# A change to a kernel

A Trainium2 kernel in raw Bass. Each change is traced through the code before it is run; then its result is given, and at the end why.

## The inputs

From the reference program:

~~~python
D_MODEL = 1024
BATCH = 1
SEQ = 256
DEPTH = 1
MIX_WIDTH = D_MODEL
POOL_WIDTH = MIX_WIDTH // 2
POOL_WINDOWS = (2, 4, 8, 16)
N_POOL_GROUPS = len(POOL_WINDOWS)
POOL_GROUP_WIDTH = POOL_WIDTH // N_POOL_GROUPS
ATTN_WIDTH = MIX_WIDTH - POOL_WIDTH
HEAD_DIM = 64
N_HEADS = ATTN_WIDTH // HEAD_DIM
IN_WIDTH = POOL_WIDTH + 3 * ATTN_WIDTH + N_HEADS
D_FF = 4 * D_MODEL
BLOCK_Q = 128
LN_EPS = 1e-5
NEG_INF = -1e30
ALPHA = float((2.0 * DEPTH) ** 0.25)
BETA = float((8.0 * DEPTH) ** -0.25)
DEPTH_2 = 2
N_MIXERS = 4
EPS = 1e-6
D_FF_2 = 2816
REL_BUCKETS = 32
REL_MAX_DIST = 2048
REL_HEADS = 8
A_HEADS = 8
A_HEAD_DIM = D_MODEL // A_HEADS
IDX_HEADS = 8
IDX_DIM = 64
TOPK_MAX = 256
Q_BLOCK = 128
A_SPLITS = (D_MODEL, 2 * D_MODEL, 3 * D_MODEL,
            3 * D_MODEL + IDX_HEADS * IDX_DIM,
            3 * D_MODEL + IDX_HEADS * IDX_DIM + IDX_DIM)
A_IN = 3 * D_MODEL + IDX_HEADS * IDX_DIM + IDX_DIM + IDX_HEADS
B_CHUNK = 128
B_HALF = 3 * D_MODEL
B_GROUPS = 8
def setup_inputs(seed=0):
    out = dict(first_inputs(seed))
    for name, value in second_inputs(seed + 1).items():
        if name != "x":
            out[name + "_2"] = value
    return out
def setup_inputs(seed=0):
    import zlib
    import numpy as np
    out = dict(_drawn_inputs(seed))
    spreads = {}
    factors = {'b_b_in_2': 3.995, 'b_ln_g_2': 3.398, 'b_ln_b_2': 8.0, 'b_b_sp_2': 3.303}
    for name, (base, spread) in spreads.items():
        noise = np.random.default_rng([zlib.crc32(name.encode()), seed]).standard_normal(out[name].shape)
        drawn = base * np.exp(spread * noise) if base else spread * noise
        out[name] = __import__('jax').numpy.asarray(drawn.astype(out[name].dtype))
    for name, factor in factors.items():
        out[name] = (out[name] * factor).astype(out[name].dtype)
    return out
~~~

## The kernel

This version passes the check below. Parts that the changes do not touch are left out, as marked.

~~~python
from collections import namedtuple
from contextlib import ExitStack
import numpy as np
import concourse.bass as bass
from concourse import mybir
F32 = mybir.dt.float32
F32R = mybir.dt.float32r
ACT = mybir.ActivationFunctionType
ALU = mybir.AluOpType
AX_X = mybir.AxisListType.X
P = 128
SEQ = 256
TT = SEQ // P
D = 1024
KD = D // P
N = 512
SLAB = 2048
RAW = 3
RING = 6
VW = 1024
VRING = 3
WIDTH = 512
HEADS = 8
DH1, DH2 = 64, 128
DI = 64
DFF1, DFF2, HALF_B = 4096, 2816, 3072
GROUP_B = HALF_B // 8
# ... lines 28 to 33 left out
DISTS = 384
# ... lines 35 to 55 left out
class Splits:
    def __init__(self, one, total):
        self.next, self.one, self.total = 0, one, total
    def upto(self, end):
        while self.next < min(end, self.total):
            self.one(self.next)
            self.next += 1
# ... lines 63 to 65 left out
Unit = namedtuple("Unit", "kind m i last to factor wait")
def fused_shape(first, end, chunks, tiles):
    rows = tiles // 2
    s = 2 + rows
    period = 2 if s == 3 else 3
    return Fused(
        chunks=chunks, tiles=tiles, rows=rows, s=s, lead=RING - s, period=period,
        slabs=s * period, loads=16 * s * period // RAW,
        start=first + 2 + RING - s,
        up=[first] + [first + 2 + s * c for c in range(chunks)],
        down=[first + 4 + s * c for c in range(chunks - 1)] + [end - rows])
def build(nc, dr):
    with ExitStack() as ctx:
# ... lines 79 to 84 left out
        def stage(name, signals, first=0, count=0):
            return namedtuple(name, "first end " + signals)(
                first, first + count, *[sem(f"{name}_{s}") for s in signals.split()])
# ... lines 88 to 121 left out
        vector_step, stored = sem("vector_step"), sem("stored")
        LAYER = "var_ready eps_added rstd_ready"
        FUSED = "unit_ready gate_ready hid_ready hl_hi hl_ready tp_ready ht_ready acc_ready"
        PROJ = "unit_ready evac"
        ATT = ("sc_ready bias_ready p_ready tp_ready pt_ready pv_ready att_ready "
# ... lines 127 to 130 left out
        def norm_stage(i, split_to=0):
            return Norm(TT * max(i - 1, 0), 2 * TT * i, split_to, *norm_sems)
# ... lines 133 to 136 left out
        w_in = stage("w_in", PROJ, **slabs(9))
        gates = stage("gates", "z_ready abs_ready exp_ready ln_ready cf_ready nc_hi nc_ready cq_ready")
        pool = stage("pool", "d_ready d_copied y_ready y_scaled hi_ready xt_ready")
        att1 = stage("att1", ATT)
        w_out = stage("w_out", "acc_ready", **slabs(4))
# ... lines 142 to 145 left out
        a_in = stage("a_in", PROJ, **slabs(15))
        idx = stage("idx", "rel_ready relu_ready rel_used sel_ready")
        att2 = stage("att2", ATT)
        a_out = stage("a_out", "acc_ready", **slabs(4))
# ... lines 150 to 155 left out
        SLABS = at[0]
        f_mlp = fused_shape(mlp.first, mlp.end, DFF1 // 512, 4)
        f_mix = fused_shape(mixb.first, mixb.end, HALF_B // 512, 4)
        f_ffa, f_ffb, f_ffc, f_ffd = (fused_shape(s.first, s.end, DFF2 // 256, 2) for s in (ffa, ffb, ffc, ffd))
        n0, n1, n2, n3, n4, n5, n6, n7 = (norm_stage(i, end) for i, end in enumerate(
            (f_mlp.start, f_ffa.start, ffa.end + RING, f_ffb.start, f_ffc.start, ffc.end + RING,
             f_ffd.start, 0)))
        def unit_list(stg, parts):
            out, m, ready = [], stg.first, 0
            for kind, dest, step, factor in parts:
                for i in range(1 if kind == "wide" else 2):
                    last = kind == "wide" or i == 1
                    ready += not last
                    out.append(Unit(
                        kind=kind, m=m, i=i, last=last, to=dest + i * step, factor=factor,
                        wait=(slab_used, m + (1 if kind == "wide" else 2)) if last
                        else (stg.unit_ready, ready)))
                m += 1 if kind == "wide" else 2
            assert m == stg.end
            return out
        IN_UNITS = unit_list(w_in, [("tokens", V1, N, None), ("wide", 0, 0, None), ("turned", QT1, N, DH1 ** -0.5),
                                    ("turned", KT1, N, None), ("tokens", U1, N, None)])
        A_UNITS = unit_list(a_in, [("tokens", V2, D, None), ("wide", 0, 0, None), ("turned", -1, N, None),
                                   ("turned", QT2, N, None), ("turned", QT2 + D, N, None),
# ... lines 180 to 185 stand in the diff
        SELECT_AFTER = {6: (0, 0), 7: (0, 1), 10: (1, 0), 11: (1, 1)}
        GROUPS = [(t, hh) for t in range(TT) for hh in range(2)]
# ... lines 188 to 200 left out
        def xn_tile(t):
            return hid[:, :] if t == 0 else hlf[:, 1, :]
        def acc_done(eng, src, t):
            if t == 0:
                eng.wait_ge(src.acc_ready, 1)
            else:
                eng.wait_ge(slab_used, src.end)
        def unit_done(eng, stg, f, c, t, i):
            if t == 0:
                eng.wait_ge(stg.unit_ready, c + 1 + i * f.period)
# ... lines 211 to 223 stand in the diff
        @block.sync
        def _(sp):
            def load(m, i=0):
                if m >= RAW:
                    sp.wait_ge(lo_done, m - RAW + 1 + i * RAW)
                sp.dma_start(raw[:, m % RAW, :], dr["slabs"][m + i * RAW]).then_inc(raw_loaded[m % RAW], 16)
            for m in range(RAW):
                load(m)
            rounds = (SLABS - RAW) // RAW
            with sp.Fori(0, rounds) as i:
                for m in range(RAW, 2 * RAW):
                    load(m, i)
# ... lines 236 to 244 stand in the diff
                if free is not None:
                    pq.wait_ge(free, count)
                src = dr["vectors"][v]
# ... lines 248 to 250 left out
            def power(n, value, eps, t, ready, base=0, to=LRSTD):
                pq.wait_ge(ready, base + t + 1)
                nc.gpsimd.tensor_scalar(st[:, VAR + t:VAR + t + 1], st[:, value:value + 1], eps, None,
                                        ALU.add).then_inc(n.eps_added, 1)
                pq.wait_ge(n.eps_added, base + t + 1)
                nc.gpsimd.tensor_tensor(st[:, to + t:to + t + 1], st[:, VAR + t:VAR + t + 1],
                                        st[:, HALF:HALF + 1], ALU.pow).then_inc(n.rstd_ready, 1)
            def rms(n):
                for t in range(TT):
                    power(n, SQ + t, EPS, t, n.sq_ready, n.tiles, RSTD)
            pq.dma_start(idf[:, :], dr["identity"]).then_inc(const_loaded, 16)
            pq.dma_start(causal[:, :], dr["causal"]).then_inc(const_loaded, 16)
            for place, name in ((reg[0:BUCKETS, BUCK:BUCK + DISTS], "buckets"),
# ... lines 264 to 268 left out
                pq.dma_start(place, dr[name]).then_inc(small_loaded, 16)
# ... lines 270 to 276 left out
            pq.dma_start(dr["table"], reg[0:HEADS, TABLE:TABLE + DISTS]).then_inc(table_stored, 16)
            pq.wait_ge(pool.d_ready, 2)
            for t in range(TT):
                pq.dma_start(h[:, t, :], dr["x"][t * P:(t + 1) * P, :]).then_inc(h_loaded, 16)
# ... lines 281 to 304 left out
            pq.dma_start(reg[:, WSP:WSP + 8 * P], dr["w_sp"]).then_inc(wsp_loaded, 16)
# ... lines 306 to 326 left out
        def _(act):
            def hi(m, f=None, i=0):
                act.wait_ge(raw_loaded[m % RAW], 16 * (m // RAW + 1) + (i * f.loads if f else 0))
                if m >= RING:
                    act.wait_ge(slab_used, m - RING + 1 + (i * f.slabs if f else 0))
                nc.scalar.activation(whi[:, m % RING, :], raw[:, m % RAW, :], ACT.Copy).then_inc(hi_done, 1)
            splits = Splits(hi, SLABS)
# ... lines 334 to 337 left out
            def square(n, t):
                act.wait_ge(n.sum_ready, n.tiles + t + 1)
# ... lines 340 to 342 left out
            def norm(n, squares=True, first=False):
                for t in range(TT):
                    if first:
                        square(n, t)
                    for j in range(2):
                        tp_to_xt(n.tp_ready, n.halves + 2 * t + j, 4 * j, t, n.hi_ready)
                    if squares and not first:
                        square(n, t)
                    if t == 0:
                        splits.upto(min(splits.next + 1, n.split_to))
            def fused(stg, f, gate, width):
                def hidden_hi(c, t, i):
                    act.wait_ge(stg.hid_ready, 2 * c + t + 1 + i * 2 * f.period)
                    if c > 0:
                        act.wait_ge(stg.tp_ready, f.rows * (2 * c + t - 1) + i * 2 * f.rows * f.period)
                    nc.scalar.activation(hl[:, t, 0, 0:width], hid[:, t * N:t * N + width], ACT.Copy)\
                      .then_inc(stg.hl_hi, 1)
                def turned(c, t, i):
                    for j in range(f.rows):
                        g = f.rows * (2 * c + t) + j
                        act.wait_ge(stg.tp_ready, g + 1 + i * 2 * f.rows * f.period)
                        nc.scalar.activation(ht[:, t, :, 2 * j:2 * j + 2, :],
                                             tp[:, g % 2, :].rearrange("p (i q n) -> p i q n", i=2, q=2),
# ... lines 366 to 378 stand in the diff
                splits.upto(f.start)
                gate(0, 0, 0)
                hidden_hi(0, 0, 0)
                gate(0, 1, 0)
# ... lines 383 to 389 stand in the diff
                def gate(c, t, i):
                    unit_done(act, stg, f, c, t, i)
                    if c == 0:
                        act.wait_ge(n.rstd_ready, n.tiles + t + 1)
                    nc.scalar.activation(hid[:, t * N:t * N + 256], mm[:, t, 0:256], ACT.Silu,
                                         scale=st[:, RSTD + t:RSTD + t + 1])\
                      .then_inc(stg.gate_ready, 1)
                return gate
            def relu_gate(c, t, i):
                unit_done(act, mlp, f_mlp, c, t, i)
                if c > 0:
                    act.wait_ge(mlp.hl_ready, 2 * c + t - 1 + i * 2 * f_mlp.period)
                nc.scalar.activation(hid[:, t * N:(t + 1) * N], mm[:, t, :], ACT.Relu)\
                  .then_inc(mlp.gate_ready, 1)
            def gelu_gate(c, t, i):
                act.wait_ge(mixb.unit_taken, 2 * c + t + 1 + i * 2 * f_mix.period)
                nc.scalar.activation(hid[:, t * N:(t + 1) * N], hid[:, t * N:(t + 1) * N],
                                     ACT.Gelu_apprx_tanh).then_inc(mixb.gate_ready, 1)
            def attention(a, tiles, base, end, between):
                def exps(g):
                    act.wait_ge(a.bias_ready, g + 1)
                    if g >= 2:
                        act.wait_ge(a.tp_ready, key_blocks(g))
                    keys = P * (GROUPS[g][0] + 1)
                    s = scores_of(g)
                    for i in range(4):
                        n, r = NEG + 4 * (g % 2) + i, RS + 4 * g + i
                        ins = nc.scalar.activation(
                            hid[:, place_of(g) + i * keys:place_of(g) + (i + 1) * keys],
                            s[:, i, :], ACT.Exp, bias=st[:, n:n + 1],
                            accum_out=st[:, r:r + 1])
                    ins.then_inc(a.p_ready, 1)
                def turned(g):
                    if g >= 2:
                        act.wait_ge(a.pv_ready, g)
                    for kb in range(GROUPS[g][0] + 1):
                        n = key_blocks(g) + kb
                        act.wait_ge(a.tp_ready, n + 1)
                        nc.scalar.activation(ptf[:, place_of(g) + kb * N:place_of(g) + (kb + 1) * N],
                                             tp[:, n % 2, :], ACT.Copy).then_inc(a.pt_ready, 1)
                def to_xt(t):
                    for j in range(tiles // 4):
# ... lines 432 to 445 stand in the diff
                act.dma_start(hlf[:, j, :], dr["x_turned"][:, j, :]).then_inc(x_loaded[j], 16)
            for j in range(2):
# ... lines 448 to 450 left out
                splits.upto(j + 1)
            splits.upto(4)
            act.wait_ge(const_loaded, 32)
            nc.scalar.activation(idr[:, :], idf[:, :], ACT.Copy).then_inc(idr_ready, 1)
            for n, u in enumerate(IN_UNITS):
# ... lines 456 to 467 left out
            def pooled():
# ... lines 469 to 494 left out
            for n, u in enumerate(B_UNITS):
                splits.upto(u.m + RING)
                v = reg[:, u.to:u.to + N]
                act.wait_ge(b_in.evac, n + 1)
# ... lines 499 to 505 left out
        def _(dve):
# ... lines 507 to 511 left out
            def lo(m, f=None, i=0):
                dve.wait_ge(hi_done, m + 1 + (i * f.slabs if f else 0))
                nc.vector.tensor_tensor(wlo[:, m % RING, :], raw[:, m % RAW, :], whi[:, m % RING, :],
                                        ALU.subtract).then_inc(lo_done, 1)
            splits = Splits(lo, SLABS)
# ... lines 517 to 549 left out
            def rms(n, t, v):
                vec_wait(v)
                dve.wait_ge(n.rstd_ready, n.tiles + t + 1)
                for j in range(2):
                    nc.vector.scalar_tensor_tensor(xn_tile(t)[:, j * N:(j + 1) * N], half(t, j),
                                                   st[:, RSTD + t:RSTD + t + 1], vec_of(v, N, j * N),
                                                   ALU.mult, ALU.mult).then_inc(n.xn_ready, 1)
            def gained(n, t, j, v):
                nc.vector.tensor_tensor(xn_tile(t)[:, j * N:(j + 1) * N], half(t, j), vec_of(v, N, j * N),
                                        ALU.mult).then_inc(n.xn_ready, 1)
            def add_acc(n, src, t, factor, v=None):
# ... lines 561 to 570 left out
                if v is not None:
                    dve.wait_ge(n.sum_ready, n.tiles + t + 1)
                    gained(n, t, 1, v)
            def to_xt(n, t):
                for j in range(2):
                    tp_to_xt(n.hi_ready, n.halves + 2 * t + j, 4 * j, t, n.xt_ready)
            def norm(n, src, factor, v, first=False):
                for t in range(TT):
                    if first:
# ... lines 580 to 584 left out
            def fused(stg, f, unit, width):
                def hidden_lo(c, t, i):
                    dve.wait_ge(stg.hl_hi, 2 * c + t + 1 + i * 2 * f.period)
                    nc.vector.tensor_tensor(hl[:, t, 1, 0:width], hid[:, t * N:t * N + width],
# ... lines 589 to 612 stand in the diff
                    dve.wait_ge(stg.gate_ready, 2 * c + t + 1 + i * 2 * f.period)
                    x = hid[:, t * N:t * N + 256]
                    nc.vector.scalar_tensor_tensor(x, mm[:, t, 256:512], st[:, RSTD + t:RSTD + t + 1], x,
                                                   ALU.mult, ALU.mult).then_inc(stg.hid_ready, 1)
                return unit
            def squared_unit(c, t, i):
                dve.wait_ge(mlp.gate_ready, 2 * c + t + 1 + i * 2 * f_mlp.period)
# ... lines 620 to 622 left out
            def mixed_unit(c, t, i):
# ... lines 624 to 642 left out
                if c + 1 < f_mix.chunks:
                    normalize_v(c + 1, t)
            def normalize_v(c, t):
# ... lines 646 to 650 left out
                step(nc.vector.scalar_tensor_tensor(x, x, st[:, MV + 2 * t:MV + 2 * t + 1],
                                                    vec_of(v, N, (c % 2) * N), ALU.subtract, ALU.mult))
# ... lines 653 to 659 stand in the diff
                    s = scores_of(g)
                    post(g, s)
                    if g >= 2:
                        dve.wait_ge(a.p_ready, g - 1)
                    mx, neg = st[:, MX:MX + 4], st[:, NEG + 4 * (g % 2):NEG + 4 * (g % 2) + 4]
                    step(nc.vector.tensor_reduce(mx, s, AX_X, ALU.max))
                    if a is att1:
                        cq = st[:, CQ + 8 * t + 4 * hh:CQ + 8 * t + 4 * hh + 4]
                        step(nc.vector.tensor_tensor(mx, mx, cq, ALU.add))
                        nc.vector.tensor_tensor(neg, cq, mx, ALU.subtract).then_inc(a.bias_ready, 1)
                    else:
                        nc.vector.tensor_scalar(neg, mx, -1.0, None, ALU.mult).then_inc(a.bias_ready, 1)
                def scaled(g):
                    dve.wait_ge(a.pv_ready, g + 1)
                    r = RS + 4 * g
                    step(nc.vector.reciprocal(st[:, REC:REC + 4], st[:, r:r + 4]))
                    if g == 2:
                        dve.wait_ge(a.xtp_ready, tiles // 4)
                    hh = GROUPS[g][1]
                    nc.vector.tensor_tensor(by_head(att[:, hh * 4 * width:(hh + 1) * 4 * width]),
                                            by_head(mm[:, g % 2, 0:4 * width]),
                                            spread(st[:, REC:REC + 4], [[1, 4], [0, width]]), ALU.mult)\
                      .then_inc(a.att_ready, 1)
                    dve.wait_ge(a.att_ready, g + 1)
                def turned(t):
                    for j in range(tiles // 4):
                        tp_to_xt(a.hi_ready, tiles // 4 * t + j, base + 4 * j, t, a.xt_ready)
                maxima(0)
                maxima(1)
                between()
# ... lines 690 to 700 stand in the diff
                dve.wait_ge(*u.wait)
                if u.kind == "wide" and stg is w_in:
                    nc.vector.tensor_scalar(reg[0:HEADS, GZ:GZ + SEQ], mm[0:HEADS, n % 2, 0:SEQ],
                                            st[0:HEADS, BF:BF + 1], None, ALU.add).then_inc(gates.z_ready, 1)
                    return
                if u.kind == "wide":
                    nc.vector.tensor_copy(reg[:, KI:KI + SEQ], mm[:, n % 2, 0:SEQ])
                    nc.vector.tensor_scalar(st[:, WI:WI + 16], mm[:, n % 2, SEQ:SEQ + 16],
                                            HEADS ** -0.5, None, ALU.mult).then_inc(stg.evac, 1)
                    return
                to = hid[:, u.i * N:(u.i + 1) * N] if u.to < N and u.kind == "turned" and u is not None \
                    and stg is a_in and u.m == A_UNITS[QI_UNIT].m else reg[:, u.to:u.to + N]
                if u.factor is None:
                    ins = nc.vector.tensor_copy(to, mm[:, n % 2, :])
                else:
                    ins = nc.vector.tensor_scalar(to, mm[:, n % 2, :], u.factor, None, ALU.mult)
                ins.then_inc(stg.evac, 1)
            for j in range(2):
# ... lines 719 to 722 left out
                  .then_inc(x_lo, 1)
                splits.upto(j + 1)
# ... lines 725 to 732 stand in the diff
                    dve.wait_ge(gates.ln_ready, 1)
                    step(nc.vector.scalar_tensor_tensor(z, z, 0.0, e, ALU.min, ALU.subtract))
# ... lines 735 to 748 left out
            def mask_diagonal(g, s):
# ... lines 750 to 752 left out
            def pooled():
                evacuate(w_in, len(IN_UNITS) - 1, IN_UNITS[-1])
# ... lines 755 to 764 left out
                          .then_inc(pool.y_scaled, 1)
                dve.wait_ge(pool.hi_ready, 1)
# ... lines 767 to 773 stand in the diff
                to_xt(n0, t)
            fused(mlp, f_mlp, squared_unit, N)
            for t in range(TT):
                layer(l1, mlp, t, 2).then_inc(n1.sum_ready, 1)
                dve.wait_ge(n1.sum_ready, n1.tiles + t + 1)
# ... lines 779 to 783 left out
            norm(n2, ffa, 0.5, 5, first=True)
            def index(g):
                t, hh = GROUPS[g]
                keys = P * (t + 1)
                score = reg[:, SCORE:SCORE + keys]
                dve.wait_ge(idx.relu_ready, g + 1)
                for i in range(4):
                    rel = hlf[:, g % 2, i * keys:(i + 1) * keys]
                    w = WI + 8 * t + 4 * hh + i
                    if hh == 0 and i == 0:
                        step(nc.vector.tensor_scalar(score, rel, st[:, w:w + 1], 0.0, ALU.mult, ALU.add))
                    elif i < 3:
                        step(nc.vector.scalar_tensor_tensor(score, rel, st[:, w:w + 1], score,
                                                            ALU.mult, ALU.add))
                    else:
                        nc.vector.scalar_tensor_tensor(score, rel, st[:, w:w + 1], score, ALU.mult, ALU.add)\
                          .then_inc(idx.rel_used, 1)
                        dve.wait_ge(idx.rel_used, g + 1)
            def select(t, part):
                keys = P * (t + 1)
                score, sel = reg[:, SCORE:SCORE + keys], reg[:, SEL + t * SEQ:SEL + t * SEQ + keys]
# ... lines 805 to 807 left out
                for r in range(TOPK // 16):
                    step(nc.vector.max(out=st[:, TOP:TOP + 8], in_=score))
                    step(nc.vector.match_replace(out=score, in_to_replace=st[:, TOP:TOP + 8],
                                                 in_values=score, imm_value=TAKEN))
                if part == 0:
                    return
# ... lines 814 to 822 stand in the diff
                    select(*SELECT_AFTER[n])
            dve.wait_ge(bias_loaded, 16)
            def bias_and_select(g, s):
                t, hh = GROUPS[g]
                keys = P * (t + 1)
                bias = htf[:, :].rearrange("p (i n) -> p i n", i=HEADS)[:, 4 * hh:4 * hh + 4, SEQ - keys:SEQ]
                step(nc.vector.scalar_tensor_tensor(s, s, DH2 ** -0.5, bias, ALU.mult, ALU.add))
# ... lines 830 to 836 stand in the diff
            fused(ffc, f_ffc, gated_unit(ffc, f_ffc), 256)
            norm(n5, ffc, 0.5, 8)
            def stats(n):
                u = B_UNITS[n]
                dve.wait_ge(b_in.gelu_ready, n + 1)
# ... lines 842 to 848 stand in the diff
                    dve.wait_ge(n5.rstd_ready, n5.tiles + n + 1)
                nc.vector.scalar_tensor_tensor(reg[:, u.to:u.to + N], mm[:, n % 2, :],
# ... lines 851 to 856 stand in the diff
            for t in range(TT):
                nc.vector.bn_aggr(st[:, MV + 2 * t:MV + 2 * t + 2],
# ... lines 859 to 862 left out
            fused(ffd, f_ffd, gated_unit(ffd, f_ffd), 256)
            for t in range(TT):
                add_acc(n7, ffd, t, 0.5)
                rms(n7, t, 22)
        @block.tensor
        def _(pe):
            def product(out, a, b, first, last):
                nc.tensor.matmul(out, a[0], b[0], start=first, stop=False)
                nc.tensor.matmul(out, a[0], b[1], start=False, stop=False)
                return nc.tensor.matmul(out, a[1], b[0], start=False, stop=last)
# ... lines 873 to 893 left out
            def project(stg, n, u, between=None):
                if n >= 2:
                    if stg is not w_in or n - 2 < GATE_UNIT:
                        pe.wait_ge(stg.evac, n - 1)
                    elif n - 2 == GATE_UNIT:
                        pe.wait_ge(gates.z_ready, 1)
                    else:
                        pe.wait_ge(stg.evac, n - 2)
                if u.kind == "tokens":
                    token_unit(n % 2, u.m, u.i, u.last, stg.unit_ready, between=between)
                elif u.kind == "turned":
                    for j in range(2):
                        for k in range(KD):
                            if k % 4 == 0:
                                pe.wait_ge(lo_done, u.m + k // 4 + 1)
                            ins = product(mm[:, n % 2, j * SEQ:(j + 1) * SEQ],
                                          col(u.m + k // 4, k % 4, (2 * u.i + j) * P, P), x_all(k),
                                          k == 0, k == KD - 1)
                            if u.last and j == 1 and k % 4 == 3:
                                ins.then_inc(slab_used, 1)
                    if not u.last:
                        ins.then_inc(stg.unit_ready, 1)
                else:
                    pe.wait_ge(lo_done, u.m + 1)
                    for k in range(KD):
                        ins = product(mm[:, n % 2, 0:SEQ], wide(u.m, k, 0, P), x_all(k), k == 0, k == KD - 1)
                    if stg is a_in:
                        for t in range(TT):
                            for k in range(KD):
                                ins = product(mm[:, n % 2, SEQ + 8 * t:SEQ + 8 * t + 8], x_tile(k, t),
                                              wide(u.m, k, P, 8), k == 0, k == KD - 1)
                    ins.then_inc(slab_used, 1)
# ... lines 926 to 938 left out
            def turn_norm(n, t, src=None):
                src = xn_tile(t) if src is None else src
                for j in range(2):
                    g = 2 * t + j
                    pe.wait_ge(n.xn_ready, n.halves + g + 1)
                    if g >= 2:
                        pe.wait_ge(n.xt_ready, n.halves + g - 1)
                    for k in range(4):
                        ins = nc.tensor.transpose(tp[:, g % 2, k * P:(k + 1) * P],
                                                  src[:, (4 * j + k) * P:(4 * j + k + 1) * P], idf[:, :])
                    ins.then_inc(n.tp_ready, 1)
            def fused(stg, f, norm, following=None, source=None, spatial=None, at=4):
                def up(c, t, i, between=None):
                    if c > 0 and spatial is None:
                        pe.wait_ge(stg.hid_ready, 2 * c + t - 1 + i * 2 * f.period)
# ... lines 954 to 959 left out
                def turn(c, t, i):
                    pe.wait_ge(stg.hl_ready, 2 * c + t + 1 + i * 2 * f.period)
                    for j in range(f.rows):
                        g = f.rows * (2 * c + t) + j
                        if g >= 2:
                            pe.wait_ge(stg.ht_ready, g - 1 + i * 2 * f.rows * f.period)
                        for part in range(2):
                            for q in range(2):
                                ins = nc.tensor.transpose(
                                    tp[:, g % 2, (2 * part + q) * P:(2 * part + q + 1) * P].bitcast(F32R),
                                    hl[:, t, part, (2 * j + q) * P:(2 * j + q + 1) * P], idr[:, :])
                        ins.then_inc(stg.tp_ready, 1)
                def down(c, t, i):
                    pe.wait_ge(stg.ht_ready, f.rows * (2 * c + t + 1) + i * 2 * f.rows * f.period)
# ... lines 974 to 985 left out
                    if c == f.chunks - 1 and t == 0:
                        ins.then_inc(stg.acc_ready, 1)
                def chunk(c, i):
                    up(c, 0, i)
                    turn(c - 1, 1, i)
                    down(c - 1, 0, i)
                    up(c, 1, i)
                    turn(c, 0, i)
                    down(c - 1, 1, i)
                def turn_tile():
                    turn_norm(norm, 1, source)
                up(0, 0, 0, (at, turn_tile) if norm is not None else None)
                if norm is not None:
                    if at == KD:
                        turn_tile()
                    pe.wait_ge(norm.xt_ready, norm.halves + 4)
                up(0, 1, 0)
                turn(0, 0, 0)
# ... lines 1004 to 1030 stand in the diff
                def turn_probs(g):
                    t, hh = GROUPS[g]
                    pe.wait_ge(a.p_ready, g + 1)
# ... lines 1034 to 1042 left out
                def values(g):
                    t, hh = GROUPS[g]
                    pe.wait_ge(a.pt_ready, key_blocks(g) + t + 1)
                    if g >= 2:
                        pe.wait_ge(a.att_ready, g - 1)
                    for i in range(4):
                        for kb in range(t + 1):
                            p = place_of(g) + kb * N + i * P
                            ins = nc.tensor.matmul(mm[:, g % 2, i * width:(i + 1) * width], ptf[:, p:p + P],
                                                   value(kb, 4 * hh + i), start=kb == 0, stop=kb == t)
                    ins.then_inc(a.pv_ready, 1)
                def turn_att(t):
                    pe.wait_ge(a.att_ready, 2 * t + 2)
                    for j in range(tiles // 4):
                        g = tiles // 4 * t + j
                        if g >= 2:
                            pe.wait_ge(a.xt_ready, g - 1)
                        for k in range(4):
                            ins = nc.tensor.transpose(tp[:, g % 2, k * P:(k + 1) * P],
# ... lines 1062 to 1067 stand in the diff
                turn_probs(1)
# ... lines 1069 to 1075 stand in the diff
                turn_probs(2)
                out_slab(out, 0, 0)
                values(2)
# ... lines 1079 to 1083 left out
                turn_att(1)
                if a is att2:
                    pe.wait_ge(a.xt_ready, tiles // 2)
                out_slab(out, 1, 0)
                out_slab(out, 1, 1)
                if a is att1:
                    pe.wait_ge(a.xt_ready, tiles // 2)
                out_slab(out, 1, 2)
                following()
                out_slab(out, 1, 3)
            pe.wait_ge(x_lo, 1)
            for n, u in enumerate(IN_UNITS[:-1]):
                project(w_in, n, u, (4, lambda: pe.wait_ge(x_lo, 2)) if n == 0 else None)
# ... lines 1097 to 1105 left out
            pe.wait_ge(w_in.evac, len(IN_UNITS) - 3)
# ... lines 1107 to 1115 left out
            def pooled():
                project(w_in, len(IN_UNITS) - 1, IN_UNITS[-1])
                pe.wait_ge(bands_loaded, 16)
                pe.wait_ge(w_in.evac, len(IN_UNITS) - 1)
                band = h[:, :, :].rearrange("p t d -> p (t d)")
                def banded(out, t, kind, g, first, last):
                    b = (4 * kind + g) * P
                    return nc.tensor.matmul(out, reg[:, U1 + t * N + g * P:U1 + t * N + (g + 1) * P],
                                            band[:, b:b + P], start=first, stop=last)
# ... lines 1125 to 1136 left out
                                               reg[:, POOLW + g * P:POOLW + (g + 1) * P],
                                               htf[:, g * SEQ:(g + 1) * SEQ], start=True, stop=True)
                    ins.then_inc(pool.y_ready, 1)
# ... lines 1140 to 1146 stand in the diff
            pe.wait_ge(n1.xt_ready, n1.halves + 2)
            fused(ffa, f_ffa, n1, at=KD)
            turn_norm(n2, 0)
            pe.wait_ge(n2.xt_ready, n2.halves + 2)
            def index_scores(g):
                t, hh = GROUPS[g]
                if g == 0:
                    pe.wait_ge(a_in.evac, QI_UNIT + 1)
# ... lines 1155 to 1157 left out
                for i in range(4):
                    head = 4 * hh + i
                    r, c = half_of(head)
                    ins = nc.tensor.matmul(scores_of(g)[:, i, :],
# ... lines 1162 to 1185 stand in the diff
            fused(ffc, f_ffc, n4, lambda: turn_norm(n5, 0))
            pe.wait_ge(n5.xt_ready, n5.halves + 2)
            for n, u in enumerate(B_UNITS):
                project(b_in, n, u, (4, lambda: turn_norm(n5, 1)) if n == 0 else None)
                if n == 0:
                    pe.wait_ge(n5.xt_ready, n5.halves + 4)
            pe.wait_ge(b_in.evac, len(B_UNITS))
# ... lines 1193 to 1202 left out
            fused(mixb, f_mix, None, lambda: turn_norm(n6, 0), spatial=spatial)
            pe.wait_ge(n6.xt_ready, n6.halves + 2)
            fused(ffd, f_ffd, n6)
def mix_pieces(c):
    out, at = [], c * N
    while at < (c + 1) * N:
        g = at // GROUP_B
        end = min((g + 1) * GROUP_B, (c + 1) * N)
# ... lines 1211 to 1229 left out
def kernel(**inputs):
# ... lines 1231 to 1233 left out
    x, w_in, w_mix = a["x"][0], a["w_in"][0], a["a_w_in_2"][0]
    q = WIDTH
    fout = 4 * WIDTH
    gate = np.zeros((D, P), w_in.dtype)
# ... lines 1238 to 1241 left out
    def ffn(l, i):
        up, down = a["ffn_w_in_2"][l, i], a["ffn_w_out_2"][l, i]
# ... lines 1244 to 1291 left out
    dr = {k: nc.dram_tensor(f"{k}_dram", v.shape, F32, kind="ExternalInput").ap() for k, v in arrays.items()}
    dr["table"] = nc.dram_tensor("table_dram", [HEADS, DISTS], F32, kind="Internal").ap()
    dr["tables"] = nc.dram_tensor("tables_dram", [P, HEADS * DISTS], F32, kind="Internal").ap()
    dr["out"] = nc.dram_tensor("out_dram", [SEQ, D], F32, kind="ExternalOutput").ap()
# ... lines 1296 to 1298 left out
~~~

## The check

Each version is built for the chip and then run in the instruction-level simulator with its race detector on. The run must end, and the outputs must be finite and agree with the reference within bounds. A version can fail by a data race, a semaphore race, a deadlock, NaN or inf, wrong values, a read of memory that it has not written, or a refusal by the build. The simulator fills memory that was never written with NaN and refuses most reads of bytes that still belong to an earlier tile. The race detector takes semaphore waits and drains, with what follows from them, as order. Queue order serves between TensorE's matmuls and transposes, except in the row-tile case below; on another engine it does not order a compute instruction's write after an earlier compute instruction's read, whatever the distance. It also counts as data races, when nothing orders them, two engines on one PSUM bank and 32-partition quadrant, reads included; two matmuls from different row tiles of one tiling mode into one bank and quadrant; and two Pool instructions in which different Q7 cores both read or both write the same 16 partitions, the cores being counted from each operand's start partition. A wait on an engine's compute instruction covers its earlier compute instructions. Most reads of SBUF or PSUM bytes last written under another tensor's name are refused, padding included.

## Change 1, to the kernel above

~~~diff
--- before.py
+++ after.py
@@ -180,6 +180,7 @@
                                    ("turned", KT2, N, None), ("turned", KT2 + D, N, None),
                                    ("tokens", V2 + N, D, None)])
         B_UNITS = unit_list(b_in, [("tokens", VB + c * N, HALF_B, None) for c in range(HALF_B // N)])
+        LAST_A = len(A_UNITS) - 1
         GATE_UNIT = 2
         QI_UNIT = 4
         INDEX_AFTER = {4: 0, 5: 1, 8: 2, 9: 3}
@@ -211,13 +212,14 @@
             else:
                 eng.wait_ge(slab_used, f.up[c] + 2 + i * f.slabs)
         def turns(eng, f, first, body):
-            c, full = first, (f.chunks - first - (f is f_ffd)) // f.period
+            last = f.chunks - 1
+            c, full = first, (last - first) // f.period
             if full > 1:
                 with eng.Fori(0, full) as i:
                     for r in range(f.period):
                         body(c + r, i)
                 c += full * f.period
-            while c < f.chunks:
+            while c < last:
                 body(c, 0)
                 c += 1
         block = ctx.enter_context(nc.Block())
@@ -236,9 +238,11 @@
             for m in range(RAW * (rounds + 1), SLABS):
                 load(m)
             for t in range(TT):
-                sp.wait_ge(n7.xn_ready, n7.halves + 2 * t + 2)
-                sp.dma_start(dr["out"][t * P:(t + 1) * P, :], xn_tile(t)).then_inc(stored, 16)
-            sp.wait_ge(stored, 16 * TT)
+                for j in range(2):
+                    sp.wait_ge(n7.xn_ready, n7.halves + 2 * t + j + 1)
+                    sp.dma_start(dr["out"][t * P:(t + 1) * P, j * N:(j + 1) * N],
+                                 xn_tile(t)[:, j * N:(j + 1) * N]).then_inc(stored, 16)
+            sp.wait_ge(stored, 16 * 2 * TT)
         @block.gpsimd
         def _(pq):
             def load_vec(v, free, count):
@@ -366,13 +370,12 @@
                                              ACT.Copy).then_inc(stg.ht_ready, 1)
                 def chunk(c, i):
                     m = f.up[c] + f.lead
-                    for j in range(min(f.s - 1, SLABS - m)):
+                    for j in range(f.s - 1):
                         hi(m + j, f, i)
                     gate(c, 0, i)
                     turned(c - 1, 1, i)
                     hidden_hi(c, 0, i)
-                    if m + f.s - 1 < SLABS:
-                        hi(m + f.s - 1, f, i)
+                    hi(m + f.s - 1, f, i)
                     gate(c, 1, i)
                     turned(c, 0, i)
                     hidden_hi(c, 1, i)
@@ -383,7 +386,16 @@
                 turned(0, 0, 0)
                 hidden_hi(0, 1, 0)
                 turns(act, f, 1, chunk)
-                splits.next = f.up[f.chunks] + f.lead
+                last = f.chunks - 1
+                splits.next = f.up[last] + f.lead
+                splits.upto(f.up[last] + f.lead + f.s - 1)
+                gate(last, 0, 0)
+                turned(last - 1, 1, 0)
+                hidden_hi(last, 0, 0)
+                turned(last, 0, 0)
+                splits.upto(f.up[last] + f.lead + f.s)
+                gate(last, 1, 0)
+                hidden_hi(last, 1, 0)
                 splits.upto(stg.end + 4 - f.rows)
                 turned(f.chunks - 1, 1, 0)
             def silu_gate(stg, f, n):
@@ -432,14 +444,16 @@
                         tp_to_xt(a.xtp_ready, tiles // 4 * t + j, base + 4 * j, t, a.hi_ready)
                 exps(0)
                 exps(1)
+                if a is att1:
+                    splits.upto(end)
                 between()
                 turned(0)
                 turned(1)
                 exps(2)
                 to_xt(0)
-                splits.upto(end)
                 turned(2)
                 exps(3)
+                splits.upto(end)
                 turned(3)
                 to_xt(1)
             for j in range(2):
@@ -589,24 +603,30 @@
                                             hl[:, t, 0, 0:width], ALU.subtract).then_inc(stg.hl_ready, 1)
                 def chunk(c, i):
                     m = f.up[c] + f.lead
-                    for j in range(min(f.s - 1, SLABS - m)):
+                    for j in range(f.s - 1):
                         lo(m + j, f, i)
                     unit(c, 0, i)
                     hidden_lo(c, 0, i)
-                    if m + f.s - 1 < SLABS:
-                        lo(m + f.s - 1, f, i)
+                    lo(m + f.s - 1, f, i)
                     unit(c, 1, i)
                     hidden_lo(c, 1, i)
                 splits.upto(f.start)
                 for t in range(TT):
                     unit(0, t, 0)
                     hidden_lo(0, t, 0)
+                last = f.chunks - 1
                 if unit is mixed_unit:
-                    for c in range(1, f.chunks):
+                    for c in range(1, last):
                         chunk(c, 0)
                 else:
                     turns(dve, f, 1, chunk)
-                splits.next = f.up[f.chunks] + f.lead
+                splits.next = f.up[last] + f.lead
+                splits.upto(f.up[last] + f.lead + f.s - 1)
+                unit(last, 0, 0)
+                hidden_lo(last, 0, 0)
+                splits.upto(f.up[last] + f.lead + f.s)
+                unit(last, 1, 0)
+                hidden_lo(last, 1, 0)
                 splits.upto(stg.end + 4 - f.rows)
             def gated_unit(stg, f):
                 def unit(c, t, i):
@@ -653,7 +673,7 @@
                 nc.vector.scalar_tensor_tensor(x, x, st[:, LRSTD + t:LRSTD + t + 1],
                                                vec_of(v + 1, N, (c % 2) * N), ALU.mult, ALU.add)\
                   .then_inc(vln.done, 1)
-            def attention(a, width, tiles, base, end, post, between):
+            def attention(a, width, tiles, base, end, post, between, filler):
                 def maxima(g):
                     t, hh = GROUPS[g]
                     dve.wait_ge(a.sc_ready, g + 1)
@@ -690,11 +710,12 @@
                 maxima(2)
                 scaled(0)
                 scaled(1)
-                splits.upto(end - 1)
                 turned(0)
                 maxima(3)
+                filler()
+                splits.upto(end - 1)
+                scaled(2)
                 splits.upto(end)
-                scaled(2)
                 scaled(3)
                 turned(1)
             def evacuate(stg, n, u):
@@ -725,8 +746,9 @@
             step(nc.vector.memset(reg[0:HEADS, ONES:ONES + SEQ], 1.0))
             dve.wait_ge(small_loaded, 6 * 16)
             for n, u in enumerate(IN_UNITS[:-1]):
+                splits.upto(u.m + 2)
+                evacuate(w_in, n, u)
                 splits.upto(u.m + RING)
-                evacuate(w_in, n, u)
                 if n == GATE_UNIT + 3:
                     z, e = reg[0:HEADS, GZ:GZ + SEQ], reg[0:HEADS, GE:GE + SEQ]
                     cf = reg[0:HEADS, CF:CF + SEQ]
@@ -767,7 +789,8 @@
                 nc.vector.tensor_tensor(xt[:, 1, 0:4, :].rearrange("p k n -> p (k n)"), htf[:, D:2 * D],
                                         xt[:, 0, 0:4, :].rearrange("p k n -> p (k n)"), ALU.subtract)\
                   .then_inc(pool.xt_ready, 1)
-            attention(att1, DH1, WIDTH // P, WIDTH // P, w_in.end + RING, mask_diagonal, pooled)
+            attention(att1, DH1, WIDTH // P, WIDTH // P, w_in.end + RING, mask_diagonal, pooled,
+                      lambda: None)
             dve.wait_ge(h_loaded, 16 * TT)
             for t in range(TT):
                 layer(l0, w_out, t, 0, lambda j, ins: ins.then_inc(n0.xn_ready, 1))
@@ -814,9 +837,9 @@
                 step(nc.vector.tensor_scalar(sel, score, TAKEN / 2, MASKED, ALU.is_gt, ALU.mult))
                 diagonal = reg[:, SEL + t * SEQ + keys - P:SEL + t * SEQ + keys]
                 step(nc.vector.tensor_tensor(diagonal, diagonal, causal[:, :], ALU.add))
-            for n, u in enumerate(A_UNITS[:-1]):
+            for n, u in enumerate(A_UNITS[:-2]):
+                evacuate(a_in, n, u)
                 splits.upto(u.m + RING)
-                evacuate(a_in, n, u)
                 if n in INDEX_AFTER:
                     index(INDEX_AFTER[n])
                 if n in SELECT_AFTER:
@@ -830,7 +853,8 @@
                 sel = reg[:, SEL + t * SEQ:SEL + t * SEQ + keys]
                 step(nc.vector.tensor_tensor(s, s, spread(sel, [[0, 4], [1, keys]]), ALU.add))
             attention(att2, DH2, D // P, 0, a_in.end + RING, bias_and_select,
-                      lambda: evacuate(a_in, len(A_UNITS) - 1, A_UNITS[-1]))
+                      lambda: evacuate(a_in, LAST_A - 1, A_UNITS[LAST_A - 1]),
+                      lambda: evacuate(a_in, LAST_A, A_UNITS[LAST_A]))
             norm(n3, a_out, 1.0, 6)
             fused(ffb, f_ffb, gated_unit(ffb, f_ffb), 256)
             norm(n4, ffb, 0.5, 7)
@@ -842,7 +866,6 @@
                 at = BN + 36 * u.i + 6 * (n // 2)
                 return nc.vector.bn_stats(st[:, at:at + 6], reg[:, u.to:u.to + N])
             for n, u in enumerate(B_UNITS):
-                splits.upto(u.m + RING)
                 vec_wait(9 + n // 4)
                 dve.wait_ge(*u.wait)
                 if n < 2:
@@ -851,6 +874,7 @@
                                                st[:, RSTD + u.i:RSTD + u.i + 1],
                                                vec_of(9 + n // 4, N, (n // 2 % 2) * N), ALU.mult, ALU.add)\
                   .then_inc(b_in.evac, 1)
+                splits.upto(u.m + RING)
                 if n > 0:
                     stats(n - 1)
             step(stats(len(B_UNITS) - 1))
@@ -1004,27 +1028,27 @@
                 chunk(1, 0)
                 last = f.chunks - 1
                 if spatial is None:
-                    turns(pe, f._replace(chunks=last), 2, chunk)
+                    turns(pe, f, 2, chunk)
                 else:
                     for c in range(2, last):
                         chunk(c, 0)
                 up(last, 0, 0)
                 turn(last - 1, 1, 0)
                 down(last - 1, 0, 0)
+                turn(last, 0, 0)
                 up(last, 1, 0)
-                turn(last, 0, 0)
                 down(last, 0, 0)
                 down(last - 1, 1, 0)
                 turn(last, 1, 0)
                 down(last, 1, 0)
-            def attention(a, score, value, width, out, between, following):
+            def attention(a, score, value, width, out, between, filler, following):
                 tiles = HEADS * width // P
-                def scores(g, turn_after=None):
+                def scores(g):
                     t, hh = GROUPS[g]
                     if g >= 2:
                         pe.wait_ge(a.p_ready, g - 1)
                     for i in range(4):
-                        if i == turn_after:
+                        if a is att1 and (g, i) == (3, 3):
                             turn_att(0)
                         ins = score(scores_of(g)[:, i, :], t, 4 * hh + i, P * (t + 1))
                     ins.then_inc(a.sc_ready, 1)
@@ -1062,6 +1086,8 @@
                                                       att[:, (4 * j + k) * P:(4 * j + k + 1) * P], idf[:, :])
                         ins.then_inc(a.xtp_ready, 1)
                 scores(0)
+                if a is att2:
+                    pe.wait_ge(a_in.evac, LAST_A - 1)
                 scores(1)
                 between()
                 turn_probs(0)
@@ -1069,7 +1095,8 @@
                 scores(2)
                 values(0)
                 values(1)
-                scores(3, turn_after=2)
+                scores(3)
+                filler(lambda: turn_att(0))
                 if a is att1:
                     pe.wait_ge(pool.xt_ready, 1)
                 pe.wait_ge(a.xt_ready, tiles // 4)
@@ -1140,7 +1167,7 @@
                 pe.wait_ge(pool.y_scaled, 4)
             attention(att1, score1, lambda kb, head: reg[:, V1 + kb * N + head * DH1:
                                                          V1 + kb * N + (head + 1) * DH1],
-                      DH1, w_out, pooled, lambda: turn_norm(n0, 0, h[:, 0, :]))
+                      DH1, w_out, pooled, lambda turn: None, lambda: turn_norm(n0, 0, h[:, 0, :]))
             pe.wait_ge(n0.xt_ready, n0.halves + 2)
             pe.wait_ge(idr_ready, 1)
             fused(mlp, f_mlp, n0, lambda: turn_norm(n1, 0), h[:, 1, :], at=KD)
@@ -1162,24 +1189,28 @@
                                            hid[r:r + 64, c + t * P:c + (t + 1) * P],
                                            reg[r:r + 64, KI:KI + keys], start=True, stop=True)
                 ins.then_inc(idx.rel_ready, 1)
-            for n, u in enumerate(A_UNITS[:-1]):
+            for n, u in enumerate(A_UNITS[:-2]):
                 project(a_in, n, u, (6, lambda: turn_norm(n2, 1)) if n == 0 else None)
                 if n == 0:
                     pe.wait_ge(n2.xt_ready, n2.halves + 4)
                 if n in INDEX_AFTER:
                     index_scores(INDEX_AFTER[n])
-            pe.wait_ge(a_in.evac, len(A_UNITS) - 2)
+            pe.wait_ge(a_in.evac, LAST_A - 3)
             pe.wait_ge(idx.relu_ready, 4)
             def score2(out, t, head, keys):
                 c = head * SEQ
                 return nc.tensor.matmul(out, reg[:, QT2 + c + t * P:QT2 + c + (t + 1) * P],
                                         reg[:, KT2 + c:KT2 + c + keys], start=True, stop=True)
-            def last_unit():
-                project(a_in, len(A_UNITS) - 1, A_UNITS[-1])
-                pe.wait_ge(a_in.evac, len(A_UNITS))
+            def v_tile0():
+                project(a_in, LAST_A - 1, A_UNITS[LAST_A - 1])
+                pe.wait_ge(a_in.evac, LAST_A)
+            def v_tile1(turn):
+                pe.wait_ge(att2.att_ready, 1)
+                project(a_in, LAST_A, A_UNITS[LAST_A], (4, turn))
+                pe.wait_ge(a_in.evac, LAST_A + 1)
             attention(att2, score2, lambda kb, head: reg[:, V2 + kb * D + head * DH2:
                                                          V2 + kb * D + (head + 1) * DH2],
-                      DH2, a_out, last_unit, lambda: turn_norm(n3, 0))
+                      DH2, a_out, v_tile0, v_tile1, lambda: turn_norm(n3, 0))
             pe.wait_ge(n3.xt_ready, n3.halves + 2)
             fused(ffb, f_ffb, n3, lambda: turn_norm(n4, 0))
             pe.wait_ge(n4.xt_ready, n4.halves + 2)
~~~

### Trace

1. Hunks in order.
- LAST_A = 14, since A_UNITS has 15 units: tokens 0,1; wide 2; turned 3 to 12; tokens 13,14.
- `turns` stops at chunks-1.
- The output is stored in halves, `stored` 64.
- ACT and DVE `fused` peel the last chunk.
- ACT `attention` moves `splits.upto(end)`.
- DVE `attention` gains `filler` and moves its splits.
- The DVE loops over IN, A and B units evacuate before splitting ahead.
- PE `fused` turns (last,0) before `up(last,1)`.
- PE `attention`: units 13 and 14 move into it, `turn_att(0)` sits inside unit 14 for att2 and at (3,3) for att1, and the evac waits change.

2. Do the loop trips cover every chunk? mlp: chunks 8, s 4, lead 2, period 3. On ACT, full=(7-1)//3=2, so chunks 1..6, then 7 is peeled. ffn: chunks 11, s 3, lead 3, period 2. full=9//2=4 gives 1..8, then 9 alone, then 10 peeled. mix: chunks 6, full=4//3=1, so 1..4 are unrolled; DVE uses `range(1, last)`, also 1..4. PE from 2: ffn (10-2)//2=4 gives 2..9, as before. Counts agree.

3. Does ffd run past SLABS without the `min`? With ffd starting at F, the end is F+33. Chunk 9 has m=F+2+24+3=F+29 and touches F+29..F+31. The peeled chunk uses `upto`, which stops at `self.total`. In bounds.

4. Peeled chunk: let U = up[last]. `turn(last,0)` needs hl_ready for (last,0), hence up(last,0), gate, unit, hidden_hi, hidden_lo. ACT does gate(last,0), turned(last-1,1), hidden_hi(last,0) before it waits for that turn. PE has issued turn(last-1,1) and down(last-1,0) first. In mlp, down(last-1,0) needs slabs U+2 and U+3, and the first split batch reaches U+4. In ffn it needs U+2, already split. DVE's next lo waits for hi(U+5), which ACT issues after turned(last,0); that depends only on hidden_lo(last,0), which DVE did earlier. There is no cycle.

5. Is ht[:,0] overwritten while down(last-1,0) reads it? turned(last,0) waits on tp_ready from a turn after that down, and the Trainium skill says MATMULs start and complete in program order, so it is covered. tp slots: `stg.ht_ready, g - 1` still guards each. For hid, gate(last,1) follows turned(last-1,1), which implies hl_ready of (last-1,1), so the DVE read is over. hl[:,1] is guarded by tp_ready rows*2c.

6. Tail slabs: in mlp the tail reaches U+7, whose hi waits slab_used U+2, given by up(last,1). ffn reaches U+6, needing U+1. ACT has hidden_hi(last,1) behind it and PE has finished up(last,1). acc_ready at down(last,0) still follows down(last-1,0).

7. Mix: would spatial(c,0) sit inside up(c,1), making turn(last,0) wait for ever? The body of `up` and of `spatial` is left out. The printed chunk has no separate call, and `up(c, t, i)` is the only place that tests `spatial`. Nothing printed ties tile 0's spatial product to up(c,1). No fault shows here; it stays an unseen line.

8. Stores: `rms` increments xn_ready once per half, and halves+2t+j+1 names exactly that half. The slices are disjoint from what the next instruction writes. Four DMAs give 64, and only the total is waited for. Sound.

9. IN_UNITS: `splits.upto(u.m + 2)` gives the slabs of unit n before its evacuation. ACT may stand at hi(u.m+5), whose raw load needs lo(u.m+2). For n=0 that lo comes after evacuate(0), which needs only lo(0), lo(1) and the x operands. ACT's hi(0..3) came earlier, and x work precedes the loop. It proceeds.

10. A_UNITS and B_UNITS without the early split: the fused tail leaves lo up to first+2, and unit 0 needs first and first+1. Later, unit n-1 splits to its m+6, at least u.m+4, more than the u.m+2 that unit n and ACT's hi(u.m+5) need. stats(n-1) needs gelu n-1, which needs evac n, already given. No circle appears.

11. att1 on ACT: `splits.upto(end)` now precedes pooled. With E = w_in.end, hi(E+5) needs slab_used E, so the last unit, 8. PE runs scores(0), scores(1), then project(8), which waits evac 6 (units 0,1,3..6), none behind ACT's exps. The raw load of E+5 needs lo(E+2); DVE's loop reached E+3. It closes. turn_att(0) at i=3 waits att_ready 2, and DVE scales 0 and 1 before maxima(3).

12. att2 score operands. scores(0) uses heads 0..3: QT2 units 5,6 and KT2 units 9,10. `pe.wait_ge(a_in.evac, LAST_A - 3)` is 11, covering units 0..10. Heads 4..7 use 7,8,11,12; the wait before scores(1) is 13, covering 0..12. `idx.relu_ready, 4` frees the score banks and the hid queries.

13. Unit 13, bank 1: project waits evac 12, freeing unit 11's bank. values(0) and values(1) use key block 0 only, and `evac, LAST_A` = 14 covers unit 13. Unit 14, bank 0: values(0) wrote it and scaled(0) reads it. Does evac 13 alone protect it? No, but `att2.att_ready, 1` does. scaled(1) reads bank 1 meanwhile, a different bank. values(2), bank 0 and key block 1, follows evac 15.

14. xt: unit 14 still reads tile 1's x after turn_att(0), while ACT and DVE write att into xt at `base + 4 * j, t` with t=0. Tile 0's columns are last read by unit 13, before the transposes on PE. to_xt(1) comes only after turn_att(1), past unit 14. The halves are disjoint.

15. att2 cycle test. DVE: maxima 0,1, evac 13, maxima 2, scaled 0,1, turned(0), maxima 3, evac 14. turned(0) needs turn_att(0), inside unit 14; that unit's slabs were already split for unit 13, and it needs att_ready 1, then 2, both given. maxima 3 needs scores(3), before the filler. evac 14 waits slab_used a_in.end, from unit 14. PE then turns probs 2; ACT turned(2), exps(3), splits. ACT's hi(a_in.end+5) needs slab_used a_in.end and lo(a_in.end+2), which DVE reaches in `upto(end - 1)` before scaled(2). out_slab(0,0) is served by the loop's lo up to a_in.end+1. All move.

16. Weighing: no fault was found. The riskiest new access is unit 14's write to mm bank 0 beside scaled(0), closed by `pe.wait_ge(att2.att_ready, 1)`; next is the mix reorder over unseen lines. The forecast is a pass.

Verdict before the run: it passes the check (chance of passing: 84 in 100).

### Result

The version passed the check.

## Why change 1 passed

A near version deadlocked:

~~~text
DeadlockException: Deadlock detected!
simulate(): machine quiescent with 47 timeline(s) still parked — deadlock:
  core 0 I-142: parked on SemWait { wait: SyncWait { sync_type: semaphore, id: 174, ant_name: Some("l1_var_ready"), wait_mode: sem_ge_imm, wait_value: Some(1), wait_reg: None }, receive_overhead_ns: 35 }
  core 0 I-2010: parked on SemWait { wait: SyncWait { sync_type: semaphore, id: 106, ant_name: Some("hi_done"), wait_mode: sem_ge_imm, wait_value: Some(45), wait_reg: None }, receive_overhead_ns: 7 }
[cut]
~~~

From that version to this one:

~~~diff
--- before.py
+++ after.py
@@ -394,4 +394,5 @@
                 hidden_hi(last, 0, 0)
                 turned(last, 0, 0)
+                splits.upto(f.up[last] + f.lead + f.s)
                 gate(last, 1, 0)
                 hidden_hi(last, 1, 0)
~~~

The place most easily broken is the peeled last chunk, where ACT and DVE must interleave slab splits with hidden tiles. DVE runs `splits.upto(f.up[last] + f.lead + f.s)` before `unit(last, 1, 0)`, and each `lo` waits for `hi_done` of its slab. ACT's `hidden_hi(last, 1, 0)` waits `stg.hid_ready`, raised by that unit. ACT must therefore issue the slab's `hi` first, which its own `splits.upto(f.up[last] + f.lead + f.s)` before `gate(last, 1, 0)` does.

In mlp the first slab is 13 (9 + 4), `up[last]` is 13 + 2 + 24 = 39, and 39 + 2 + 4 = 45, so DVE's last `lo` there is slab 44, waiting for `hi_done` 45. The near version lacks ACT's line: `hi(44)` would come only in `splits.upto(stg.end + 4 - f.rows)`, behind `hidden_hi(last, 1, 0)`. The message shows I-2010 parked on `hi_done` 45, likely that `lo`; the wait on `l1_var_ready` is likely downstream.

With the line present, `hi(44)` needs `lo(41)` and `slab_used` 39, both reached earlier, and follows `turned(last, 0, 0)`. PE now issues `turn(last, 0, 0)` before `up(last, 1, 0)`; of the last chunk's hidden tiles that turn needs only tile 0's. The deciding rule, that a wait must not precede on its queue the work that meets it, comes from the code's waits and the message.

On a chip. No chip run of this version is shown, and a pass in the simulator leaves that open.

The trace in hindsight. The forecast was right. Step 4 decided it: it follows DVE's wait for `hi(U+5)`, slab 44 in mlp, to ACT's issue of it after `turned(last,0)`. Two side remarks are false, and neither touches the forecast: step 1 says that units 13 and 14 move into PE's `attention`, but unit 14 already ran there as `last_unit`, so only unit 13 enters and unit 14 shifts to `filler`; step 7 says that `up` is the only place that tests `spatial`, but the `if spatial is None:` that chooses between `turns` and the plain loop in PE's `fused` tests it too. Step 6's tail bounds recount: in mlp U+7 is slab 46, waiting `slab_used` 41, which is U+2. Step 7 rested on left-out lines, the body of `up` and `spatial`; the pass settles that doubt for the simulator. Steps 12 to 15 hold on recount: 15 A units, `att2.att_ready` 1 for bank 0, and `upto(end - 1)` reaching past `a_in.end+2`.

To carry over. When a loop's last trip is peeled on several engines that pass slabs through semaphores, check for each split one engine waits for that the other issues it before its own next wait on the first engine, and compute the slab number for the last trip.
